# A change to a kernel

A Trainium2 kernel in raw Bass. Each change is traced through the code before it is run; then its result is given, and at the end why.

## The inputs

From the reference program:

~~~python
D_MODEL = 1024
BATCH = 1
SEQ = 256
DEPTH = 2
CHUNK = 64
Q_BLOCK = 128
RMS_EPS = 1e-6
LN_EPS = 1e-5
ROPE_THETA = 500000.0
ROPE_FRACTION = 4
DIFF_HEADS = D_MODEL // 256
DIFF_HEAD_DIM = 64
DIFF_WIDTH = DIFF_HEADS * 2 * DIFF_HEAD_DIM
CONV_CHANNELS = D_MODEL - DIFF_WIDTH
CONV_WIDTH = 31
SSM_CHANNELS = D_MODEL // 4
SSM_GROUP = 16
SSM_GROUPS = SSM_CHANNELS // SSM_GROUP
SSM_STATE = 64
DT_MIN = 1e-3
DT_MAX = 1e-1
MLA_V_DIM = 128
MLA_HEADS = (D_MODEL - SSM_CHANNELS) // MLA_V_DIM
MLA_NOPE_DIM = 128
MLA_ROPE_DIM = 64
MLA_Q_RANK = D_MODEL // 4
MLA_KV_RANK = D_MODEL // 8
MLA_ROPE_THETA = 10000.0
D_FF = -(-8 * D_MODEL // (3 * 256)) * 256
EVEN_IN = 3 * DIFF_WIDTH + 2 * CONV_CHANNELS
ODD_IN = SSM_CHANNELS + MLA_Q_RANK + MLA_KV_RANK + MLA_ROPE_DIM
GRID_W = 64
CTX_LEN = 256
HEAD_DIM = 64
NA_HEADS = 8
NA_WIN_H = 8
NA_WIN_W = 16
GQA_Q_HEADS = 8
GQA_KV_HEADS = 2
GQA_REP = GQA_Q_HEADS // GQA_KV_HEADS
NA_WIDTH = NA_HEADS * HEAD_DIM
EPS = 1e-6
def setup_inputs(seed=0):
    out = dict(first_inputs(seed))
    for name, value in second_inputs(seed + 1).items():
        if name != "x":
            out[name + "_2"] = value
    return out
def setup_inputs(seed=0):
    import zlib
    import numpy as np
    out = dict(_drawn_inputs(seed))
    spreads = {}
    factors = {'l0_mix_post': 2.814,
     'l0_subln': 3.302,
     'l0_conv_ln_g': 3.852,
     'l0_conv_ln_b': 3.678,
     'l0_ffn_pre': 3.1,
     'l0_ffn_post': 4.4,
     'l1_mix_pre': 4.204,
     'l1_mix_post': 5.059,
     'l1_a_re': 8.0,
     'l1_a_im': 2.829,
     'l1_log_dt': 3.027,
     'l1_b_re': 4.218,
     'l1_b_im': 3.778,
     'l1_c_re': 3.853,
     'l1_c_im': 4.103,
     'l1_b_glu': 8.0,
     'l1_q_norm': 8.0,
     'l1_kv_norm': 5.542,
     'l1_ffn_pre': 4.02,
     'l1_ffn_post': 6.093,
     'b_mod_2': 5.56,
     'norm1_2': 8.0,
     'na_rpb_2': 8.0,
     'q_gain_2': 8.0,
     'k_gain_2': 8.0,
     'norm2_2': 5.361,
     'final_norm_2': 2.82}
    for name, (base, spread) in spreads.items():
        noise = np.random.default_rng([zlib.crc32(name.encode()), seed]).standard_normal(out[name].shape)
        drawn = base * np.exp(spread * noise) if base else spread * noise
        out[name] = __import__('jax').numpy.asarray(drawn.astype(out[name].dtype))
    for name, factor in factors.items():
        out[name] = (out[name] * factor).astype(out[name].dtype)
    return out
~~~

## The kernel

This version passes the check below. Parts that the changes do not touch are left out, as marked.

~~~python
from contextlib import ExitStack
import numpy as np
import concourse.bass as bass
from concourse import mybir
F32 = mybir.dt.float32
F32R = mybir.dt.float32r
I32 = mybir.dt.int32
ALU = mybir.AluOpType
ACT = mybir.ActivationFunctionType
AX_X = mybir.AxisListType.X
P = 128
D = 1024
SEQ = 256
TT = SEQ // P
KD = D // P
# ... lines 16 to 29 left out
CONV_C, CONV_W, CONV_T = D // 2, 31, (D // 2) // P
TAP_GROUPS, TAP_COLS = 8, SEQ + 28
# ... lines 32 to 36 left out
CTX, XS = 0, 1
WINDOWS = (0, 8, 24, 32)
ARENA = 18560
VEC = [("l0_mix_pre", 8), ("l0_ffn_pre", 8), ("l1_mix_pre", 8), ("l1_ffn_pre", 8), ("norm1_0", 8), ("norm1_1", 8),
       ("norm2_0", 8), ("norm2_1", 8), ("q_norm", 2), ("kv_norm", 1), ("dw_w", CONV_T * 4 * TAP_GROUPS), ("dw_b", CONV_T),
       ("ln_g", CONV_T), ("ln_b", CONV_T), ("b_glu", SSM_T), ("d_skip", SSM_J), ("a_re", SSM_J), ("a_im", SSM_J),
       ("log_dt", SSM_J), ("b_mod", 96), ("c", 16)]
ROW = [("subln", 128), ("lq1", 64), ("lk1", 64), ("lq2", 64), ("lk2", 64), ("q_gain_0", 64), ("k_gain_0", 64),
       ("q_gain_1", 64), ("k_gain_1", 64)]
CON = [("ident", 128), ("colmask", 64), ("cos_a", 16), ("sin_a", 16),
# ... lines 47 to 60 left out
def constants():
# ... lines 62 to 65 left out
    put("ident", np.eye(P))
# ... lines 67 to 87 left out
def lay_out(x):
# ... lines 89 to 95 left out
    taps = np.zeros((4 * TAP_GROUPS, CONV_C), f)
    taps[0:CONV_W] = np.asarray(x["l0_dw_w"]).reshape(CONV_W, CONV_C)
    v["dw_w"] = taps.reshape(TAP_GROUPS, 4, CONV_T, 4, 32).transpose(1, 4, 2, 3, 0).reshape(P, -1)
# ... lines 99 to 105 left out
    r = {"subln": x["l0_subln"], "lq1": x["l0_lambda_q1"], "lk1": x["l0_lambda_k1"], "lq2": x["l0_lambda_q2"],
         "lk2": x["l0_lambda_k2"]}
# ... lines 108 to 137 left out
class Plan:
# ... lines 139 to 143 left out
    def gemm(self, name, w, widths, at=None, pair=None, halves=1, modulated=(), k_groups=None):
# ... lines 145 to 151 left out
        for n, width in enumerate(widths):
# ... lines 153 to 156 left out
        for ks in groups:
            for n, (col, width, parts) in enumerate(tiles):
# ... lines 159 to 190 left out
def build(nc, a, out):
# ... lines 192 to 227 left out
    norm_no = {n: i for i, n in enumerate(NORMS)}
    RES = ["out0", "ffn0", "out1", "ffn1", "o_c0", "ffn_c0", "o_x0", "ffn_x0", "o_x1", "ffn_x1"]
    res_no = {n: i for i, n in enumerate(RES)}
    GATED = RES[4:]
    gate_no = {n: i for i, n in enumerate(GATED)}
# ... lines 233 to 236 left out
    col_no = {n: i for i, n in enumerate([*UNDIVIDED, *SPREAD])}
    early_no = {n: i for i, n in enumerate(EARLY)}
# ... lines 239 to 242 left out
    x_half_at = {n: TT * i for i, n in enumerate(RES[0:4])}
    late_no = {n: i for i, n in enumerate(LATE_MOD)}
    late_base = {n: sum(blocks for _, _, blocks in list(LATE_MOD.values())[:i]) for i, n in enumerate(LATE_MOD)}
# ... lines 246 to 254 left out
        unit_at[n] = n_units
        n_units += u
    head_at = {n: u // 2 for n, u in unit_at.items()}
    y_at = {"mla": 0, "c0": MH, "x0": MH + 8, "x1": MH + 16}
    qt_at = {"c0": 0, "x0": 3, "c1": 6, "x1": 7}
    with ExitStack() as stack:
        def sb(name, shape, dt=F32, st=stack):
            return st.enter_context(nc.sbuf_tensor(name, shape, dt))
        def sem(name):
            return stack.enter_context(nc.semaphore(name))
        ones, avg = sb("ones", [P, P]), sb("avg", [P, P])
        con = sb("con", [P, NC])
        vec = sb("vec", [P, NV])
        row = sb("row", [P, NR])
        mod = sb("mod", [P, 2, 4, 12, 2])
        small = sb("small", [P, 400])
# ... lines 271 to 277 stand in the diff
        X = sb("X", [P, TT, D])
        Y = sb("Y", [P, TT, D])
        xh = sb("xh", [P, KD, SEQ], F32R)
        xl = sb("xl", [P, KD, SEQ], F32R)
        xf = sb("xf", [P, 2, 512])
        gain = sb("gain", [P, D])
        hh = sb("hh", [P, DN_CH, SEQ], F32R)
        hl = sb("hl", [P, DN_CH, SEQ], F32R)
        arena = sb("arena", [P, ARENA])
        with ExitStack() as first:
            cw = sb("cw", [P, KD, 32 + 22], F32, first)
        extra = sb("extra", [P, TT * D])
        C = extra[:, :].rearrange("p (t d) -> p t d", t=TT)
        used = {}
        def view(phase, *shape, at=None):
            n = int(np.prod(shape))
# ... lines 294 to 319 left out
        tap_w = arena[:, 0:CONV_T * 4 * TAP_GROUPS * 32].rearrange("p (n c) -> p n c", c=32)
# ... lines 321 to 399 left out
        bank = [stack.enter_context(nc.psum_tensor(f"bank{i}", [P, 512], F32)) for i in range(8)]
        scratch, modbank = bank[6], bank[7]
# ... lines 402 to 411 left out
        def V_(name, k=None):
            s, e = VCOL[name]
            return vec[:, s:e] if k is None else vec[:, s + k:s + k + 1]
        def R_(name):
            return row[:, RCOL[name][0]:RCOL[name][1]]
        ident = C_("ident")
# ... lines 418 to 438 left out
        lamp, lam = scalars(2), scalars(1)
# ... lines 440 to 442 left out
        nscale, csilu = scalars(8), scalars(16)
        dt, mag4, th, th4, th64, kf, cs, fre, fim, t8a, t8b, den = (scalars(8) for _ in range(12))
        ki = scalars(8).bitcast(I32)
        fgain = arena[:, 0:D]
        con_in, vec_in, row_in, b_in, glu_in = (sem(n) for n in ("con_in", "vec_in", "row_in", "b_in", "glu_in"))
        x_in, ctx_in, gain_in, fgain_in, bias_in = (sem(n) for n in ("x_in", "ctx_in", "gain_in", "fgain_in", "bias_in"))
        v_in = sem("v_in")
        root_spread, norm_mid, half_col = sem("root_spread"), sem("norm_mid"), sem("half_col")
        out_stored, x_in1, ident_in, lo_first = sem("out_stored"), sem("x_in1"), sem("ident_in"), sem("lo_first")
        first_row_in, first_row_hi = sem("first_row_in"), sem("first_row_hi")
        x_half, out_rows, acc_done = sem("x_half"), sem("out_rows"), sem("acc_done")
        tap_set, tap_used, tap_out = sem("tap_set"), sem("tap_used"), sem("tap_out")
        raw_loaded = [sem(f"raw_loaded{i}") for i in range(RING)]
        hi_ready, lo_ready, chunk_used = sem("hi_ready"), sem("lo_ready"), sem("chunk_used")
        const_set = sem("const_set")
        norm_ss, norm_std, norm_xn = sem("norm_ss"), sem("norm_std"), sem("norm_xn")
        norm_tr, norm_col, norm_xt, xt_split = sem("norm_tr"), sem("norm_col"), sem("norm_xt"), sem("xt_split")
        evac, o_rows, res_half = sem("evac"), sem("o_rows"), sem("res_half")
        y_half, res_ss, res_std, res_done = (sem(n) for n in ("y_half", "res_ss", "res_std", "res_done"))
# ... lines 462 to 468 stand in the diff
        glu_sig, glu_done, rope_done = sem("glu_sig"), sem("glu_done"), sem("rope_done")
        qk_tr, qk_ev, sc_done, max_done, exp_done, w_done = (sem(n) for n in ("qk_tr", "qk_ev", "sc_done", "max_done", "exp_done", "w_done"))
        o_square, wt_tr, wt_ev, pv_done, o_sq, o_std, o_norm, o_tr = (sem(n) for n in ("o_square", "wt_tr", "wt_ev", "pv_done", "o_sq", "o_std", "o_norm", "o_tr"))
        u_tr, u_ev, conv_mean, conv_sq, conv_var, conv_std, conv_xc, conv_z = (
            sem(n) for n in ("u_tr", "u_ev", "conv_mean", "conv_sq", "conv_var", "conv_std", "conv_xc", "conv_z"))
        shift_in, u_out = [sem("shift_in0"), sem("shift_in1")], [sem("u_out0"), sem("u_out1")]
        lat_ss, lat_std, lat_xn, lat_tr, lat_ev = (sem(n) for n in ("lat_ss", "lat_std", "lat_xn", "lat_tr", "lat_ev"))
        ssm_ut, ssm_uev, mla_rope, mla_tr, mla_ev = (sem(n) for n in ("ssm_ut", "ssm_uev", "mla_rope", "mla_tr", "mla_ev"))
        near_mm, near_set, c_pow, y_raw = sem("near_mm"), sem("near_set"), sem("c_pow"), sem("y_raw")
        uq_ev, bu_done, x_state, y_state, z_gelu, z_glu, z_sig = (
            sem(n) for n in ("uq_ev", "bu_done", "x_state", "y_state", "z_gelu", "z_glu", "z_sig"))
        at_sc, at_max, at_exp, at_p, at_rinv, at_tr, at_ev, at_pv, at_y = (
            sem(n) for n in ("at_sc", "at_max", "at_exp", "at_p", "at_rinv", "at_tr", "at_ev", "at_pv", "at_y"))
        scale_set, bias_set, g_sq, g_std, head_scaled, qkv_ready, qt_tr, qt_ev = (
            sem(n) for n in ("scale_set", "bias_set", "g_sq", "g_std", "head_scaled", "qkv_ready", "qt_tr", "qt_ev"))
        gate_sig, m_ready, m_tr, m_ev, gate_mm, gate_set, fin_ss, fin_std, fin, fin_half, fin_root, fin_gain, fin_act, end_done = (
            sem(n) for n in ("gate_sig", "m_ready", "m_tr", "m_ev", "gate_mm", "gate_set", "fin_ss", "fin_std", "fin", "fin_half", "fin_root", "fin_gain", "fin_act", "end_done"))
# ... lines 486 to 517 left out
        def _(sp):
# ... lines 519 to 613 left out
            for name in plan.order:
                if name.startswith("ffn"):
                    load_ffn(name, load_ctx if name == "ffn1" else None)
                else:
# ... lines 618 to 628 left out
                    for j in range(plan.first[name], plan.end(name)):
# ... lines 630 to 639 left out
                        if j == 7:
                            sp.dma_start(row[:, :], a["rows"].broadcast_to([P, NR])).then_inc(row_in, 16)
# ... lines 642 to 697 left out
        def _(act):
            at = [0]
            def hi_until(end):
                for j in range(at[0], min(end, plan.count)):
# ... lines 702 to 706 left out
                    if j == 0:
                        first = n // 2
                        act.wait_ge(first_row_in, 16)
                        nc.scalar.activation(wh[:, s, 0:first], raw[:, s, 0:first], ACT.Copy).then_inc(first_row_hi, 1)
# ... lines 711 to 713 left out
                    nc.scalar.activation(wh[:, s, first:n], raw[:, s, first:n], ACT.Copy).then_inc(hi_ready, 1)
# ... lines 715 to 718 left out
            def step(ins):
                steps[0] += 1
                ins.then_inc(act_step, 1)
            def settle():
                act.wait_ge(act_step, steps[0])
# ... lines 724 to 766 left out
            def norm_high(name, gains, pairs):
                for pair in pairs:
                    if pair == 3:
                        act.wait_ge(xt_split, split_at[name] + 2)
                    for k in (2 * pair, 2 * pair + 1):
                        act.wait_ge(norm_col, KD * col_no[name] + k + 1)
                        nc.scalar.activation(xh[:, k, :], column(name, k), ACT.Identity, scale=V_(gains, k), bias=zero)\
# ... lines 774 to 826 left out
            def copied_factors():
                lo, hi = slice(0, SSM_J), slice(SSM_J, None)
                act.wait_ge(half_factors, 2)
                nc.scalar.activation(b_re[:, hi], b_re[:, lo], ACT.Copy).then_inc(whole_factors, 1)
                nc.scalar.activation(b_im[:, lo], b_im[:, hi], ACT.Copy, scale=-1.0).then_inc(whole_factors, 1)
                for half, t, s, sign in ((lo, cos_n, sin_n, -1.0), (hi, sin_n, cos_n, 1.0)):
                    nc.scalar.activation(coarse_a[:, half], t[:, :, 16:20], ACT.Copy).then_inc(whole_factors, 1)
                    nc.scalar.activation(coarse_b[:, half], s[:, :, 16:20], ACT.Copy, scale=sign).then_inc(whole_factors, 1)
                for dst, src in ((fine_cos, cos_n), (fine_sin, sin_n)):
                    nc.scalar.activation(dst.rearrange("p (h j) n -> p h j n", h=2),
                                         src[:, :, 0:16].unsqueeze(1).broadcast_to([P, 2, SSM_J, 16]), ACT.Copy)\
                      .then_inc(whole_factors, 1)
            def ffn(name, sg, pieces=(), ahead=lambda: None, after_first=lambda: None):
# ... lines 840 to 844 left out
                def silu(banks):
                    for t in range(TT):
                        nc.scalar.activation(sg[:, t, :], banks[t][:, 0:GU_W], ACT.Silu,
# ... lines 848 to 853 left out
                def loop_step(j1, i):
                    def hi_in_loop(j):
# ... lines 856 to 858 left out
                        nc.scalar.activation(wh[:, s, :], raw[:, s, :], ACT.Copy).then_inc(hi_ready, 1)
# ... lines 860 to 865 left out
                for n, piece in enumerate(pieces):
# ... lines 867 to 882 left out
            prepare_roots()
            act.wait_ge(vec_in, 16)
            norm_high("mix0", "l0_mix_pre", (0,))
            hi_until(1)
            norm_high("mix0", "l0_mix_pre", (1,))
            hi_until(3)
            norm_high("mix0", "l0_mix_pre", (2,))
            hi_until(4)
            norm_high("mix0", "l0_mix_pre", (3,))
            hi_until(6)
            norm_roots("mix0", X, x_loaded)
            act.wait_ge(con_in, 16)
            def in0_until(i, part):
                hi_until(min(plan.tiles["in0"][i][2][part][0] + RING, plan.end("in0")))
            in0_until(1, 3)
            act.wait_ge(chunk_used, plan.tiles["in0"][1][2][3][0] + 1)
            backs_ready("mix0")
# ... lines 900 to 905 stand in the diff
                                     ACT.Copy).then_inc(u_ev, 1)
            def copy_u(b):
                act.wait_ge(u_ev, b + 1)
                act.dma_start(u_copy[b].rearrange("ch q c x -> q ch (c x)"), uT[:, 2 * b:2 * b + 2].rearrange("p c x -> p (c x)"))\
                   .then_inc(u_out[b], 16)
            in0_until(2, 3)
            evac_u(0)
            copy_u(0)
            in0_until(3, 1)
            evac_u(1)
            copy_u(1)
            nc.scalar.activation(dt, V_("log_dt"), ACT.Exp).then_inc(disc_a, 1)
            act.wait_ge(lam_p, 2)
            nc.scalar.activation(lamp, lamp, ACT.Exp).then_inc(lam_e, 1)
            def evac_qk0(b):
                act.wait_ge(qk_tr, b + 1)
                nc.scalar.activation(qkT[:, 2 * b:2 * b + 2, :], qk_bank0[b][:, :].rearrange("p (a b) -> p a b", a=2),
                                     ACT.Copy).then_inc(qk_ev, 1)
# ... lines 924 to 930 left out
            for t, b in enumerate(pair_of("in0", 4)):
                ins = nc.scalar.activation(v0[:, t, :], b[:, :], ACT.Copy, scale=back[:, t:t + 1])
                step(ins) if t == 0 else ins.then_inc(evac, 1)
            def evac_conv(*channels):
                for c in channels:
                    act.wait_ge(tap_used, max(c + 1, 2))
                    nc.scalar.activation(yc[:, c, :], conv_out[c], ACT.Identity, bias=V_("dw_b", c)).then_inc(tap_out, 1)
# ... lines 938 to 948 left out
            nc.scalar.activation(w0T, bank[4][:, :].rearrange("p (a b) -> p a b", a=DHEADS), ACT.Copy).then_inc(wt_ev, 1)
            act.wait_ge(wt_tr, 2)
            for b in range(2):
                nc.scalar.activation(w1T[:, 4 * b:4 * b + 4, :], bank[b][:, :].rearrange("p (a b) -> p a b", a=4),
                                     ACT.Copy).then_inc(wt_ev, 1)
# ... lines 954 to 974 left out
            step(nc.scalar.activation(spare, eps6, ACT.Silu))
            hi_until(plan.first["out0"] + 4)
            act.wait_ge(conv_xc, 2)
            for c in range(CONV_T):
                nc.scalar.activation(bank[2 + c // 2][:, SEQ * (c % 2):SEQ * (c % 2) + SEQ], yc[:, c, :], ACT.Silu,
                                     scale=V_("ln_g", c), bias=V_("ln_b", c)).then_inc(conv_z, 1)
# ... lines 981 to 999 left out
            def evac_b(b):
                act.wait_ge(b_tr, b + 1)
                for i in range(2):
                    nc.scalar.activation(bt[i][:, 2 * b:2 * b + 2, :],
                                         b_bank[b][:, 256 * i:256 * i + 256].rearrange("p (a b) -> p a b", a=2),
                                         ACT.Copy).then_inc(b_ev, 1)
# ... lines 1006 to 1009 left out
            def evac_latent(i):
                act.wait_ge(lat_tr, i + 1)
                for k in ((0, 1), (2,))[i]:
                    nc.scalar.activation(xf[:, k // 2, 256 * (k % 2):256 * (k % 2) + 256],
                                         lat_bank[i][:, 256 * (k % 2):256 * (k % 2) + 256], ACT.Identity,
                                         scale=V_("q_norm", k) if k < 2 else V_("kv_norm", 0), bias=zero).then_inc(lat_ev, 1)
# ... lines 1016 to 1022 left out
            nc.scalar.activation(uT1, ut_bank[:, :].rearrange("p (a b) -> p a b", a=2), ACT.Copy).then_inc(ssm_uev, 1)
# ... lines 1024 to 1027 left out
            for i in range(3):
                hi_until(plan.tiles["uq"][i][2][0][0] + RING)
                act.wait_ge(chunk_used, plan.tiles["uq"][i][2][-1][0] + 1)
                for t, b in enumerate(pair_of("uq", i)):
                    ins = nc.scalar.activation(q1[:, t, 384 * i:384 * i + 384], b[:, 0:384], ACT.Copy, scale=float(MN + MR) ** -0.5)
                    ins.then_inc(uq_ev, 1) if t == 0 else ins.then_inc(evac, 1)
            def evac_mla(b):
# ... lines 1035 to 1037 left out
                if b < 3:
                    ins = nc.scalar.activation(qnT[:, 2 * b:2 * b + 2, :], two, ACT.Copy)
                elif b < 6:
                    ins = nc.scalar.activation(knT[:, 2 * b - 6:2 * b - 4, :], two, ACT.Copy)
                elif b == 6:
                    ins = nc.scalar.activation(qrT[:, 0:2, :], two, ACT.Copy)
                elif b == 7:
                    nc.scalar.activation(qrT[:, 2, :], src[:, 0:256], ACT.Copy).then_inc(mla_ev, 1)
                    ins = nc.scalar.activation(krT[:, 0, :], src[:, 256:512], ACT.Copy)
                else:
                    ins = nc.scalar.activation(krT[:, 1, :], src[:, 0:256], ACT.Copy)
                ins.then_inc(mla_ev, 1)
            for i in range(3):
                act.wait_ge(chunk_used, plan.tiles["ukv"][i][2][-1][0] + 1)
                for t, b in enumerate(pair_of("ukv", i)):
                    both = b[:, :].rearrange("p (h w e) -> p h w e", h=2, w=2)
                    nc.scalar.activation(k1[:, t, 256 * i:256 * i + 256].rearrange("p (h e) -> p h e", h=2), both[:, :, 0, :],
                                         ACT.Copy).then_inc(uq_ev, 1)
                    ins = nc.scalar.activation(v1[:, t, 256 * i:256 * i + 256].rearrange("p (h e) -> p h e", h=2),
                                               both[:, :, 1, :], ACT.Copy)
# ... lines 1058 to 1068 left out
            def mla_raw(h):
                act.wait_ge(at_pv, h + 1)
                nc.scalar.activation(q1[:, 0, 0:SEQ], mla_out[:, 0:SEQ], ACT.Copy).then_inc(y_raw, 1)
            mla_exp(0)
            mla_exp(1)
            for u in range(2 * MH):
# ... lines 1075 to 1079 left out
                nc.scalar.activation(pT1[:, h % 2, 0:n, (u % 2) * P:(u % 2) * P + P],
                                     bank[u % 3][:, 0:n * P].rearrange("p (a b) -> p a b", a=n), ACT.Copy).then_inc(at_ev, 1)
# ... lines 1082 to 1098 left out
            for c in range(SSM_T):
                nc.scalar.activation(yv[:, 256 * c:256 * c + 256], scratch[:, 256 * c:256 * c + 256], ACT.Sigmoid,
                                     bias=V_("b_glu", c)).then_inc(z_sig, 1)
# ... lines 1102 to 1127 left out
            def evac_qk(name, s, first, last):
                for b, (dst, src) in list(enumerate(qk_banks(name, s)))[first:last]:
                    q = qt_at[name] + b
                    act.wait_ge(qt_tr, q + 1)
                    nc.scalar.activation(dst, src[:, :].rearrange("p (a b) -> p a b", a=2), ACT.Copy).then_inc(qt_ev, 1)
# ... lines 1133 to 1139 left out
            def half_block(s, l, ahead=lambda: None):
# ... lines 1141 to 1188 left out
                for i in range(STEPS):
                    if i >= 2 and i % 2 == 0:
                        act.wait_ge(at_pv, head_at[name] + i)
                    for e in range(2):
# ... lines 1193 to 1195 left out
                        nc.scalar.activation(pT2[:, e, 0:keys // P, (i % 2) * P:(i % 2) * P + P],
                                             unit_bank(u)[:, 0:keys].rearrange("p (a b) -> p a b", b=P), ACT.Copy)\
# ... lines 1198 to 1210 left out
                for pair in range(4):
                    act.wait_ge(m_tr, 4 * n + pair + 1)
                    nc.scalar.activation(xh[:, 2 * pair:2 * pair + 2, :],
                                         turn_banks(f"m_{name}")[pair][:, :].rearrange("p (a b) -> p a b", a=2),
                                         ACT.Copy).then_inc(m_ev, 1)
# ... lines 1216 to 1233 left out
            def last_scaled(t, n):
# ... lines 1235 to 1237 left out
                nc.scalar.activation(half, half, ACT.Copy, scale=rstd[:, t:t + 1]).then_inc(fin_act, 1)
# ... lines 1239 to 1249 left out
        def _(dve):
            v = nc.vector
            steps = [0]
            def step(ins):
                steps[0] += 1
                ins.then_inc(dve_step, 1)
            def settle(back=0):
                dve.wait_ge(dve_step, steps[0] - back)
# ... lines 1258 to 1273 left out
            def spread_norm(name, shift, last_rows):
# ... lines 1275 to 1288 left out
                def low(t, pair):
                    rows = slice(t * P, t * P + P)
                    for k in (2 * pair, 2 * pair + 1):
                        dve.wait_ge(norm_xt, xt_at[name] + KD * t + k + 1)
                        ins = v.scalar_tensor_tensor(out=xl[:, k, rows], in0=column_half(name, k, t), scalar=shift(k),
                                                     in1=words(xh)[:, k, rows], op0=ALU.add, op1=ALU.subtract)
# ... lines 1295 to 1322 left out
            def norm_low(name, gains, pairs):
                for pair in pairs:
                    for k in (2 * pair, 2 * pair + 1):
                        dve.wait_ge(norm_xt, xt_at[name] + k + 1)
                        ins = v.scalar_tensor_tensor(out=xl[:, k, :], in0=column(name, k), scalar=V_(gains, k), in1=words(xh)[:, k, :],
# ... lines 1328 to 1337 left out
            def take(name, i, put):
                tile_done(name, i)
                width = plan.tiles[name][i][1]
                for t, b in enumerate(pair_of(name, i)):
                    ins = put(t, b[:, 0:width])
                    ins.then_inc(evac, 1) if t == TT - 1 else step(ins)
            def post(name, banks, after_halves=lambda: None):
# ... lines 1345 to 1355 left out
                def addition(n, t, done):
                    x = X[:, t, 512 * n:512 * n + 512]
                    v.scalar_tensor_tensor(out=x, in0=branch(n, t), scalar=rstd[:, t:t + 1], in1=x, op0=ALU.mult,
                                           op1=ALU.add).then_inc(done, 1)
# ... lines 1360 to 1409 left out
            def spread(t, *shape):
                return t.broadcast_to([P, *shape])
# ... lines 1412 to 1417 left out
            step(v.memset(cw[:, :, :], 0.0))
# ... lines 1419 to 1437 left out
            def reduced(x, turns, count):
# ... lines 1439 to 1441 left out
                for part in (6.28125, 0.0019350051879882812, float(2 * np.pi - 6.28125 - 0.0019350051879882812)):
                    settle()
                    step(v.scalar_tensor_tensor(out=x, in0=count, scalar=-part, in1=x, op0=ALU.mult, op1=ALU.add))
                settle()
            def angles():
                lr, li = V_("a_re"), V_("a_im")
# ... lines 1448 to 1457 left out
                for at, n, x, by in ((0, 16, th4, "count"), (16, 4, th64, "count"), (20, 12, th, "powers")):
                    step(v.tensor_tensor(angle[:, :, at:at + n], spread(C_(by)[:, 0:n].unsqueeze(1), SSM_J, n),
                                         spread(x.unsqueeze(2), SSM_J, n), ALU.mult))
                settle()
                reduced(angle, turns_i, turns_f)
                step(v.tensor_tensor(mag_arg, spread(C_("powers").unsqueeze(1), SSM_J, 12), spread(t8a.unsqueeze(2), SSM_J, 12), ALU.mult))
# ... lines 1464 to 1467 left out
                step(v.tensor_tensor(den, den, t8b, ALU.add))
                settle()
                step(v.reciprocal(den, den))
            def discretise():
                lr, li = V_("a_re"), V_("a_im")
# ... lines 1473 to 1475 left out
                step(v.tensor_scalar(cos_n, cos_n, -2.0, 1.0, ALU.mult, ALU.add))
# ... lines 1477 to 1482 left out
                step(v.tensor_scalar(cs, lam_re[:, :, 1], -1.0, None, ALU.add))
# ... lines 1484 to 1489 left out
                step(v.tensor_tensor(fre, fre, t8a, ALU.add))
# ... lines 1491 to 1494 left out
            def step_factors():
# ... lines 1496 to 1502 left out
                fr, fi = (spread(f.unsqueeze(2), SSM_J, SSM_L) for f in (fre, fim))
# ... lines 1504 to 1510 left out
                v.tensor_tensor(b_im[:, hi], b_im[:, lo], b_im[:, hi], ALU.add).then_inc(half_factors, 1)
            def state_tables():
                def blocks(x, n):
                    return x.rearrange("p (j s c) -> p j s c", j=2 * SSM_J, s=n)
                def each(x, n, width):
                    return x.unsqueeze(2).broadcast_to([P, 2 * SSM_J, n, width])
                def factors(x, n, width):
                    return x.unsqueeze(3).broadcast_to([P, 2 * SSM_J, n, width])
# ... lines 1519 to 1524 left out
                step(v.tensor_tensor(table, table, t, ALU.add))
# ... lines 1526 to 1533 left out
                v.tensor_tensor(bpow_all, bpow_all, t, ALU.add).then_inc(b_bar, 1)
# ... lines 1535 to 1542 left out
                step(v.tensor_tensor(c_far, c_far, t, ALU.add))
# ... lines 1544 to 1550 left out
                yield
            def rotate(x1, x2, c, s, ta, tb, done):
                step(v.tensor_tensor(ta, x2, s, ALU.mult))
                step(v.tensor_tensor(tb, x1, s, ALU.mult))
                settle()
                step(v.tensor_tensor(x1, x1, c, ALU.mult))
                step(v.tensor_tensor(x2, x2, c, ALU.mult))
                settle()
                step(v.tensor_tensor(x1, x1, ta, ALU.subtract))
                done(v.tensor_tensor(x2, x2, tb, ALU.add))
            dve.wait_ge(con_in, 16)
            tile_done("in0", 0)
            for t, b in enumerate(pair_of("in0", 0)):
                dve.wait_ge(glu_sig, t + 1)
                v.scalar_tensor_tensor(out=u0[:, t, :], in0=b[:, :], scalar=back[:, t:t + 1], in1=g0[:, t, :], op0=ALU.mult,
                                       op1=ALU.mult).then_inc(glu_done, 1)
# ... lines 1567 to 1585 stand in the diff
                banks = pair_of("in0", i)
                xs_ = [b[:, :].rearrange("p (h d) -> p h d", d=DH) for b in banks]
                ys_ = [qk[:, t, lo:lo + DW].rearrange("p (h d) -> p h d", d=DH) for t in range(TT)]
                cos_sin = [[spread(C_(n)[:, 8 * t:8 * t + 8].unsqueeze(1), 8, 8) for n in ("cos_a", "sin_a")] for t in range(TT)]
                def scaled(out, x, factor):
                    step(v.scalar_tensor_tensor(out=out, in0=x, scalar=scale[:, t:t + 1], in1=factor, op0=ALU.mult, op1=ALU.mult))
                for t in range(TT):
                    step(v.tensor_scalar(qk[:, t, lo:lo + DW], banks[t][:, :], scale[:, t:t + 1], None, ALU.mult))
                settle()
                for t in range(TT):
                    c, s = cos_sin[t]
                    scaled(xs_[t][:, :, 16:24], xs_[t][:, :, 8:16], s)
                    scaled(xs_[t][:, :, 24:32], xs_[t][:, :, 0:8], s)
                settle()
                for t in range(TT):
                    c, s = cos_sin[t]
# ... lines 1602 to 1604 left out
                for t in range(TT):
                    x, y = xs_[t], ys_[t]
                    step(v.tensor_tensor(y[:, :, 0:8], y[:, :, 0:8], x[:, :, 16:24], ALU.subtract))
                    step(v.tensor_tensor(y[:, :, 8:16], y[:, :, 8:16], x[:, :, 24:32], ALU.add))
# ... lines 1609 to 1613 left out
            def weights(qb):
# ... lines 1615 to 1625 left out
                for h in range(DHEADS):
                    ins = v.scalar_tensor_tensor(out=s[:, 2 * h, :], in0=s[:, 2 * h + 1, :], scalar=r2[:, h:h + 1],
                                                 in1=s[:, 2 * h, :], op0=ALU.mult, op1=ALU.add)
                    ins.then_inc(w_done, 1) if h == DHEADS - 1 else step(ins)
            for qb in range(2):
# ... lines 1631 to 1636 left out
                for i, b in enumerate(banks):
                    ins = v.tensor_reduce(mx0[:, 8 * qb + per * i:8 * qb + per * i + per],
                                          bank[b][:, :].rearrange("p (u k) -> p u k", k=n), AX_X, ALU.max, negate=True)
# ... lines 1640 to 1642 left out
            dve.wait_ge(lam_e, 1)
            step(v.tensor_tensor(lam, lamp[:, 1:2], lamp[:, 0:1], ALU.subtract))
            settle()
            step(v.tensor_scalar(lam, lam, -0.2, None, ALU.add))
# ... lines 1647 to 1650 left out
            for qb in range(2):
                dve.wait_ge(o_square, qb + 1)
                sq = (s0, s1)[qb].rearrange("p a b -> p (a b)")[:, 0:DW].rearrange("p (h e) -> p h e", h=DHEADS)
                v.tensor_reduce(osq[:, 4 * qb:4 * qb + 4], sq, AX_X, ALU.add).then_inc(o_sq, 1)
            for qb in range(2):
# ... lines 1656 to 1660 left out
                step(v.tensor_tensor(o, bank[2 + qb][:, :].rearrange("p (h e) -> p h e", h=DHEADS), spread(rs.unsqueeze(2), DHEADS, P),
                                     ALU.mult))
                settle()
                v.scalar_tensor_tensor(out=o, in0=o, scalar=0.8, in1=spread(R_("subln").unsqueeze(1), DHEADS, P),
                                       op0=ALU.mult, op1=ALU.mult).then_inc(o_norm, 1)
            dve.wait_ge(conv_mean, 1)
            mean = spread(scratch[:, 0:SEQ].unsqueeze(1), CONV_T, SEQ)
# ... lines 1668 to 1674 left out
            v.tensor_tensor(yc, yc, spread(scratch[:, SEQ:].unsqueeze(1), CONV_T, SEQ), ALU.mult).then_inc(conv_xc, 1)
# ... lines 1676 to 1679 left out
            def modulation(l):
                dve.wait_ge(chunk_used, plan.mod_end[l])
                v.tensor_copy(mod_rows, modbank[:, 0:SEQ]).then_inc(mod_row, 1)
# ... lines 1683 to 1685 left out
                bm = V_("b_mod").rearrange("p (l c n) -> p l c n", l=2, c=4)[:, l]
                for c in range(4):
                    src = modbank[:, 24 * c:24 * c + 24].rearrange("p (n s) -> p n s", s=2)
                    n = slice(0, PE_MOD_TILES[l])
                    v.tensor_tensor(mod[:, l, c, n], src[:, n], spread(bm[:, c].unsqueeze(2), 12, 2)[:, n], ALU.add)\
                     .then_inc(mod_ready, 1)
                dve.wait_ge(mod_ready, 8 * l + 4)
            def mod_blocks(name):
                raw_mod, base = late_raw[name], late_base[name]
                for d in range(LATE_MOD[name][2]):
                    at = 2 * KD * (base + d)
                    for k in range(KD):
                        if k % 4 == 0:
                            dve.wait_ge(mod_loaded[k // 4], 16 * (base + d + 1))
                        for s in range(2):
                            acc = modbank[:, SEQ * s:SEQ * s + SEQ]
                            dst = late_sums[name][d][:, s, :] if k == KD - 1 else acc
                            c = csilu[:, 2 * k + s:2 * k + s + 1]
# ... lines 1704 to 1707 left out
                            else:
                                ins = v.scalar_tensor_tensor(out=dst, in0=raw_mod[:, k, :], scalar=c, in1=acc, op0=ALU.mult, op1=ALU.add)
                            ins.then_inc(mod_acc, 1)
                    yield
            def rest_of_mod(name):
                (l, tile0, blocks), no = LATE_MOD[name], late_no[name]
                dve.wait_ge(mod_added, no + 1)
                v.tensor_copy(mod_rows, modbank[:, 0:SEQ]).then_inc(mod_row, 1)
                dve.wait_ge(mod_tr, MOD_TURN[name] + 1)
                bm = V_("b_mod").rearrange("p (l c n) -> p l c n", l=2, c=4)[:, l]
                n = slice(tile0, tile0 + blocks // 2)
                for c in range(4):
                    src = modbank[:, 24 * c:24 * c + 24].rearrange("p (n s) -> p n s", s=2)
                    v.tensor_tensor(mod[:, l, c, n], src[:, n], spread(bm[:, c].unsqueeze(2), 12, 2)[:, n], ALU.add)\
# ... lines 1722 to 1735 left out
            def block_decay(c):
                by_block = decay.rearrange("p (j b) -> p j b", j=4)
                step(v.tensor_copy(by_block, spread(mag4[:, 4 * c:4 * c + 4].unsqueeze(2), 4, SSM_N)))
                settle()
                step(v.memset(by_block[:, :, 0:1], 0.0))
            def near_matrix(c):
                dve.wait_ge(near_mm, c + 1)
                for jj in range(4):
                    j = 4 * c + jj
                    ins = v.scalar_tensor_tensor(out=near[:, j, :], in0=ident, scalar=V_("d_skip", j), in1=scratch[:, P * jj:P * jj + P],
                                                 op0=ALU.mult, op1=ALU.add)
# ... lines 1747 to 1751 left out
            def latent_squares(i):
                s, e = ((256, 512), (512, 640))[i]
                dve.wait_ge(evac, plan.tile_no["in1"] + i + 1)
                for t in range(TT):
                    x = proj[:, t, s:e]
                    ins = v.tensor_tensor_reduce(q1[:, t, 256 * i:256 * i + e - s], x, x, 1.0, 0.0, ALU.mult, ALU.add,
# ... lines 1758 to 1777 left out
            def state_space():
                def two(x):
                    return x.rearrange("p (a b) -> p a b", a=2)
                for c in range(SSM_T):
# ... lines 1782 to 1787 left out
                    cos2, sin2 = (spread(x.unsqueeze(1), 2, SEQ) for x in (cosj, sinj))
# ... lines 1789 to 1796 left out
                    step(v.tensor_tensor(spun[:, 0:SEQ], spun[:, 0:SEQ], scanned[:, 0:SEQ], ALU.add))
# ... lines 1798 to 1802 left out
                    for i in range(2):
                        if i and c:
                            yield
                        step(v.tensor_tensor_scan(scanned[:, SEQ * i:SEQ * i + SEQ], decay, spun[:, SEQ * i:SEQ * i + SEQ], 0.0,
                                                  ALU.mult, ALU.add))
# ... lines 1808 to 1818 left out
                    v.tensor_tensor(z_cos, z_cos, z_sin, ALU.add).then_inc(x_state, 1)
# ... lines 1820 to 1832 left out
            for t in range(TT):
                c, s = (C_(n)[:, 32 * t:32 * t + 32].unsqueeze(1) for n in ("cos_d", "sin_d"))
                q = q1[:, t, :].rearrange("p (h d) -> p h d", h=MH)
                rotate(q[:, :, MN:MN + 32], q[:, :, MN + 32:], spread(c, MH, 32), spread(s, MH, 32), ta, tb, step)
                k = proj[:, t, 640:704].unsqueeze(1)
# ... lines 1838 to 1841 left out
                step(v.tensor_copy(key_strip[:, P * t + MR:P * t + 2 * MR].unsqueeze(1), k))
            settle()
            v.engine_nop().then_inc(mla_rope, 1)
            def mla_top(u):
# ... lines 1846 to 1849 left out
                v.tensor_reduce(nmax[:, u % 4:u % 4 + 1], bank[u % 3][:, 0:n], AX_X, ALU.max, negate=True).then_inc(at_max, 1)
# ... lines 1851 to 1878 left out
            def norm_scale(s, l, which):
                g = V_(f"norm{1 if which == 1 else 2}_{l}")
                v.scalar_tensor_tensor(out=as24(nscale), in0=mod_cols(l, which, s), scalar=1.0, in1=as24(g),
                                       op0=ALU.add, op1=ALU.mult).then_inc(scale_set, 1)
            def gate_spread(name, dst):
                dve.wait_ge(gate_mm, gate_no[name] + 1)
                for i, b in enumerate((scratch, modbank)):
                    v.tensor_copy(dst[:, 512 * i:512 * i + 512], b[:, :]).then_inc(gate_set, 1)
            def gated_rows(name, dst, n, t):
# ... lines 1888 to 1895 left out
                ins = v.tensor_tensor(dst[:, t, half], b[:, :], dst[:, t, half], ALU.add)
# ... lines 1897 to 1903 left out
            def gated_ffn(name, dst):
                dve.wait_ge(gate_set, 2 * gate_no[name] + 2)
                dve.wait_ge(chunk_used, plan.end(name))
                for t in range(TT):
# ... lines 1908 to 1911 left out
                    step(v.tensor_tensor(dst[:, t, 0:512], accb[0][t][:, :], dst[:, t, 0:512], ALU.add))
                    v.tensor_tensor(dst[:, t, 512:], accb[1][t][:, :], dst[:, t, 512:], ALU.add).then_inc(res_done, 1)
            def head_norm(name, s, l, first):
# ... lines 1915 to 1921 left out
                for t in range(TT):
                    step(v.tensor_tensor(sq, xs_[t], xs_[t], ALU.mult))
                    settle()
                    ins = v.tensor_reduce(gsq[:, cols[t]], sq, AX_X, ALU.add)
# ... lines 1926 to 1932 left out
                for t in range(TT):
                    x = xs_[t]
                    scaled = 4 * n + 2 * t + 1
                    v.tensor_tensor(x, x, spread(grs[:, cols[t]].unsqueeze(2), heads, HD), ALU.mult).then_inc(head_scaled, 1)
                    dve.wait_ge(head_scaled, scaled)
                    if nq:
                        step(v.scalar_tensor_tensor(out=x[:, 0:nq, :], in0=x[:, 0:nq, :], scalar=float(HD) ** -0.5,
                                                    in1=spread(R_(f"q_gain_{l}").unsqueeze(1), nq, HD), op0=ALU.mult,
# ... lines 1941 to 1975 left out
            def half_block(s, l, last_addition=lambda: None, ahead=None):
# ... lines 1977 to 2036 left out
                def sums(c):
# ... lines 2038 to 2043 left out
                    v.tensor_copy(rspread[:, c % 2, :].rearrange("p (u d) -> p u d", d=HD),
                                  spread(rinv2[:, at:at + 4].unsqueeze(2), 4, HD)).then_inc(at_rinv, 1)
# ... lines 2046 to 2081 left out
                def mixed(i):
# ... lines 2083 to 2085 left out
                    for t in range(TT):
                        v.tensor_tensor(m2[:, t, half], m2[:, t, half], Y[:, t, half], ALU.add).then_inc(m_ready, 1)
# ... lines 2088 to 2117 left out
            add = half_block(CTX, 0, lambda: post("ffn1", accb), lambda: early_norm(XS, 0))
            add = half_block(XS, 0, add, lambda: early_norm(CTX, 1))
# ... lines 2120 to 2128 left out
            def last_addition(t, n):
                half = slice(512 * n, 512 * n + 512)
                v.tensor_tensor(X[:, t, half], accb[n][t][:, :], X[:, t, half], ALU.add).then_inc(fin_half, 1)
# ... lines 2132 to 2154 left out
        def _(pe):
# ... lines 2156 to 2331 left out
            def root_row(name, t):
                pe.wait_ge(norm_xn, TT * norm_no[name] + t + 1)
                tr(bank[2][:, 2 * P:3 * P], rstd[:, t:t + 1].broadcast_to([P, P]), ident).then_inc(root_spread, 1)
# ... lines 2335 to 2559 left out
            pe.wait_ge(c_set, 1)
# ... lines 2561 to 2977 left out
~~~

## The check

Each version is built for the chip and then run in the instruction-level simulator with its race detector on. The run must end, and the outputs must be finite and agree with the reference within bounds. A version can fail by a data race, a semaphore race, a deadlock, NaN or inf, wrong values, a read of memory that it has not written, or a refusal by the build. The simulator fills memory that was never written with NaN and refuses most reads of bytes that still belong to an earlier tile.

## Change 1, to the kernel above

~~~diff
--- before.py
+++ after.py
@@ -271,7 +271,6 @@
         rdiag = sb("rdiag", [P, TT, P])
         sb("line", [P, LINE])
         hot = sb("hot", [P, 56])
-        tap_mask = sb("tap_mask", [P, 32])
         raw = sb("raw", [P, RING, HALF])
         wh = sb("wh", [P, RING, HALF], F32R)
         wl = sb("wl", [P, RING, HALF], F32R)
@@ -462,7 +461,7 @@
         silu_ready, h_ready, hid_tr, hid_split = sem("silu_ready"), sem("h_ready"), sem("hid_tr"), sem("hid_split")
         dve_step, act_step = sem("dve_step"), sem("act_step")
         c_silu, c_set, disc_a, disc_v, b_bar, b_tr, b_ev = (sem(n) for n in ("c_silu", "c_set", "disc_a", "disc_v", "b_bar", "b_tr", "b_ev"))
-        lam_p, lam_e = sem("lam_p"), sem("lam_e")
+        lam_q, lam_p, lam_e = sem("lam_q"), sem("lam_p"), sem("lam_e")
         half_factors, whole_factors = sem("half_factors"), sem("whole_factors")
         mod_row, mod_tr, mod_ready = sem("mod_row"), sem("mod_tr"), sem("mod_ready")
         mod_loaded, mod_acc, mod_added = [sem("mod_loaded0"), sem("mod_loaded1")], sem("mod_acc"), sem("mod_added")
@@ -900,6 +899,10 @@
             for t, b in enumerate(pair_of("in0", 1)):
                 nc.scalar.activation(g0[:, t, :], b[:, :], ACT.Sigmoid, scale=back[:, t:t + 1]).then_inc(glu_sig, 1)
             nc.scalar.activation(csilu, V_("c"), ACT.Silu).then_inc(c_silu, 1)
+            nc.scalar.activation(cw[:, :, 22:24], V_("c").rearrange("p (k s) -> p k s", s=2), ACT.Silu).then_inc(c_set, 1)
+            act.wait_ge(row_in, 16)
+            for i, q in enumerate(("lq1", "lq2")):
+                nc.scalar.activation(modbank[:, 64 + 64 * i:128 + 64 * i], R_(q), ACT.Copy).then_inc(lam_q, 1)
             def evac_u(b):
                 act.wait_ge(u_tr, b + 1)
                 nc.scalar.activation(uT[:, 2 * b:2 * b + 2, PAD:PAD + SEQ], scratch[:, :].rearrange("p (a b) -> p a b", a=2),
@@ -1567,19 +1570,21 @@
             dve.wait_ge(glu_done, 2)
             v.engine_nop().then_inc(evac, 2)
             dve.wait_ge(row_in, 16)
-            for i, (q, k) in enumerate((("lq1", "lk1"), ("lq2", "lk2"))):
-                step(v.tensor_tensor(R_(q), R_(q), R_(k), ALU.mult))
-                settle()
-                v.tensor_reduce(lamp[:, i:i + 1], R_(q), AX_X, ALU.add).then_inc(lam_p, 1)
+            dve.wait_ge(lam_q, 2)
+            for i, k in enumerate(("lk1", "lk2")):
+                pair = modbank[:, 64 + 64 * i:128 + 64 * i]
+                step(v.tensor_tensor(pair, pair, R_(k), ALU.mult))
+                settle()
+                v.tensor_reduce(lamp[:, i:i + 1], pair, AX_X, ALU.add).then_inc(lam_p, 1)
             dve.wait_ge(c_silu, 1)
-            v.tensor_copy(cw[:, :, 22:24], csilu.rearrange("p (k s) -> p k s", s=2)).then_inc(c_set, 1)
             dve.wait_ge(ident_in, 16)
-            step(v.tensor_reduce(tap_mask[:, :], ident.rearrange("p (j c) -> p c j", c=32), AX_X, ALU.add))
+            tap_mask = modbank[:, 0:32]
+            step(v.tensor_reduce(tap_mask, ident.rearrange("p (j c) -> p c j", c=32), AX_X, ALU.add))
             settle()
             w = V_("dw_w").unsqueeze(2)
             for c in range(CONV_T):
                 n = slice(4 * TAP_GROUPS * c, 4 * TAP_GROUPS * c + 4 * TAP_GROUPS)
-                v.tensor_tensor(tap_w[:, n], spread(tap_mask[:, :].unsqueeze(1), 4 * TAP_GROUPS, 32),
+                v.tensor_tensor(tap_w[:, n], spread(tap_mask.unsqueeze(1), 4 * TAP_GROUPS, 32),
                                 spread(w[:, n], 4 * TAP_GROUPS, 32), ALU.mult).then_inc(tap_set, 1)
             def take_rotated(i, lo, scale):
                 tile_done("in0", i)
~~~

### Trace

1. Hunks in order.
 - The SBUF tensor `tap_mask` [P, 32] is removed, freeing 128 B per partition.
 - Semaphore `lam_q` is added.
 - ACT gains a Silu from `V_("c")` into `cw[:, :, 22:24]` that increments `c_set`, a wait on `row_in`, and two copies of `lq1`/`lq2` into `modbank[:, 64:128]` and `[:, 128:192]`, each incrementing `lam_q`.
 - DVE gains `dve.wait_ge(lam_q, 2)`. Its lambda products now run in `modbank` instead of in `row`. It loses the copy into `cw`, and `tap_mask` becomes `modbank[:, 0:32]`. `modbank` is bank 7.

2. Shapes and legality.
 - `V_("c")` is 16 columns. Viewed as `(k s)` with s=2 it is [P, 8, 2], and `cw[:, :, 22:24]` is [P, 8, 2] too.
 - For i=0 and i=1 the lambda slices are 64:128 and 128:192, each 64 wide like the `R_` rows. The mask takes 0:32, so nothing overlaps within 512 columns.
 - ACT and DVE both write fp32 to PSUM, which the Trainium skill's PSUM page allows.
 - That page allows a VectorE instruction one tensor input from PSUM. `tensor_tensor(pair, pair, R_(k))` has one PSUM and one SBUF input. The tap product has `tap_mask` in PSUM and `w` in `vec`. The reductions have a single input. All are legal.

3. Does ACT read its inputs after they arrive? `act.wait_ge(vec_in, 16)` stands before the first `norm_high`, so `V_("c")` is loaded. The new `act.wait_ge(row_in, 16)` precedes the two row copies. The rows DMA is issued by SP at `if j == 7`. ACT has already passed `chunk_used` for part 3 of in0 tile 1. With parts 0 to 3 in each of tiles 0 and 1, that is at least chunk 7, so chunk 7 was loaded and SP has reached that iteration. The new ACT wait therefore depends on nothing ACT does later.

4. Could the new waits form a cycle? ACT's chain up to `lam_q` is `chunk_used` of tile 1, `backs_ready`, `glu_sig`, `c_silu`, `c_set`, `row_in`, `lam_q`. No DVE lambda or tap result appears in it. DVE reaches `dve.wait_ge(lam_q, 2)` after `glu_done`, which needs `glu_sig`, incremented earlier by ACT. ACT's later `act.wait_ge(lam_p, 2)` follows both `lam_q` increments, and DVE raises `lam_p` to 2 without waiting on later ACT work. The chain closes.

5. Semaphore values. `c_set` had one increment from DVE and now has one from ACT, so `pe.wait_ge(c_set, 1)` still has a single producer. `lam_q` goes 0, 1, 2 from ACT alone and is waited on at 2. `lam_p` still gets two increments from DVE. No wait can be met by a foreign increment.

6. The zeroing of `cw` stays on DVE: `step(v.memset(cw[:, :, :], 0.0))`. Formerly the c columns were written by the same engine. Can ACT's write to `cw[:, :, 22:24]` now be overtaken by the memset? The memset is in DVE's start-up code, before the main part. ACT's `norm_high("mix0", ..., (3,))` contains `act.wait_ge(xt_split, split_at[name] + 2)`, and `xt_split` belongs to the xl/xh split that DVE makes in `norm_low`. ACT also waits for tile 1's `chunk_used`, whose matmuls need that split. The Trainium skill describes the VectorE queue as strict FIFO with a flush after each operation; `settle` calls follow the memset as well. So the memset precedes ACT's write, and PE sees the zeros through `c_set`.

7. PSUM turns between ACT and DVE on bank 7. ACT's two writes end before `lam_q` is 2. DVE first touches bank 7 in the product after that wait, so ACT and DVE do not collide there. On DVE, `step` then `settle` stand between the product and the reduce, and between the mask reduction and its readers. For i=1 the product touches columns 128:192 while the i=0 reduce reads 64:128; these are disjoint and on one engine.

8. Does PE write bank 7 while the mask or lambda data are live? This is the serious question. `c_set` used to be raised by DVE after the lambda products; now ACT raises it before `lam_q`. So `pe.wait_ge(c_set, 1)` alone orders PE with neither the `modbank` copies nor the tap reads.
 - The wait stands at line 2560, late in the PE body: `def _(pe)` opens at 2154 and helpers such as `root_row` are still being defined at 2331.
 - DVE reads the modulation result through `modulation(l)`, defined near line 1680, after `conv_xc` at 1675. ACT's conv evacuation waits `tap_used`, so the convolution, which needs `tap_set`, precedes that reading.
 - PE's own instructions are in order. If the wait follows the convolution or the q/k transposes, PE has waited for `tap_set`, or for the rotated q/k that DVE makes after the tap products. Either orders bank 7.
 - The lines between 2335 and 2559 are left out, so this order is supported by position rather than displayed. An earlier modulation matmul would be a bank conflict.

9. Is bank 7 in use by another tile at this time? Step 5 of in0 uses `pair_of`, whose table is left out. The u transposes land in `scratch`, bank 6, while these tiles run. The mix0 column banks were read by ACT and DVE before tile 1 completed, so even if bank 7 held a column, that use is over. `qk_bank0` transposes need DVE's rotation, which follows the tap products. No printed line puts PE in bank 7 in the window.

10. Correction to step 9: "Step 5 of in0" means the in0 tiles 0 to 4; the finding is the same.

11. Later accumulation in bank 7. The skill's PSUM page states that ScalarE and VectorE writes do not change the written bits, so a modulation group that opens with its clearing flag overwrites the leftover mask. The later DVE sums read `acc` in `modbank` long after.

12. Removed reads and values. `lq1`/`lq2` in `row` are no longer overwritten, and the products are the same numbers. Silu of c into `cw` equals the old copy of `csilu`; `csilu` itself remains for `mod_blocks`. The extra semaphore is one more of the 256 on the core, of which some are reserved; the total cannot be formed from the printed lines. SBUF shrinks.

13. Weighing. No certain fault appears. The riskiest access is the mask and lambda data in bank 7 against PE's modulation matmuls; what closes it is PE's late position of `pe.wait_ge(c_set, 1)` beyond the convolution that depends on `tap_set`. A pass is expected, with a PSUM data race as the main alternative.

Verdict before the run: it passes the check (chance of passing: 73 in 100).

### Result

The version passed the check. It also gave the right result on a Trainium2 chip.

## Why change 1 passed

A near version failed with a data race:

~~~text
PsumBankConflict: PSUM bank conflict (core 0): DVE READ(bank7) and the earlier Activation WRITE(bank7) both use PSUM bank 7, partitions 0-31, and nothing orders them: the earlier instruction is Activation instruction #34 and engine DVE is only synchronized with Activation instructions through #33.
Prior Instruction I-2551 : ACT Activation out=[dt.float32@bank7_set+128:[[512, 128], [1, 64]]] in=[dt.float32@row_set+256:[[640, 128], [1, 64]], 0, 1, 0] func=ActivationFunctionType.Copy  update:S[lam_q]++1
[cut]
~~~

From that version to this one:

~~~diff
--- before.py
+++ after.py
@@ -1571,7 +1571,7 @@
             v.engine_nop().then_inc(evac, 2)
             dve.wait_ge(row_in, 16)
+            dve.wait_ge(lam_q, 2)
             for i, k in enumerate(("lk1", "lk2")):
                 pair = modbank[:, 64 + 64 * i:128 + 64 * i]
-                dve.wait_ge(lam_q, i + 1)
                 step(v.tensor_tensor(pair, pair, R_(k), ALU.mult))
                 settle()
~~~

The easiest place to break was bank 7, where ACT now writes two row copies that DVE then multiplies in place. ACT issues `nc.scalar.activation(modbank[:, 64 + 64 * i:128 + 64 * i], R_(q), ACT.Copy).then_inc(lam_q, 1)` for i=0 and i=1. The line that keeps it right is `dve.wait_ge(lam_q, 2)`, placed before the loop: DVE touches the bank only after both copies have completed.

The near version waited `dve.wait_ge(lam_q, i + 1)` inside the loop. On its first trip DVE waited for 1 and read columns 64:128 while ACT's second copy could still be writing columns 128:192. The message names that copy: output offset 128, `update:S[lam_q]++1`, ACT instruction #34, with DVE synchronised only through #33. The columns are disjoint, but the bank and partitions are the same. The rule is on the Trainium skill's PSUM page: two engines may not use one bank and quadrant at once, whatever the columns; the message applies the same rule.

In the changed lines after the wait, DVE works in this bank on `pair` and `tap_mask`, with `settle()` between each write and the instruction that reads it. That PE stays out of bank 7 meanwhile is shown by the passing run, not by the printed lines.

The trace in hindsight. The forecast was right. Step 7 decided it: "ACT's two writes end before `lam_q` is 2. DVE first touches bank 7 in the product after that wait". It closed the pair that the near version's message names, although its later remark about disjoint columns concerned one engine only.

Step 13 ranked another pair, PE against bank 7, as riskiest; the only run evidence points to ACT against DVE.

Step 9's "Step 5 of in0" means in0 tiles, as step 10 corrects. Step 8's line numbers for `def _(pe)` and `root_row` are each one too low: the marks put them at 2155 and 2332, and nothing rests on it. Steps 8 and 9 rested on left-out lines: the position of `pe.wait_ge(c_set, 1)` and the table behind `pair_of`. Step 3's chunk count, "at least chunk 7", assumed four parts per tile, also unprinted. The passing result settles these doubts for the simulator, and the chip run gave the right result.

To carry over. When a change stages several buffers in the same bank and quadrants of PSUM from one engine for another, check that the consumer's first access waits for every producer write there that does not itself wait for the consumer, not only for the columns it reads.
